# A change to a kernel

A Trainium2 kernel in raw Bass. Each change is traced through the code before it is run; then its result is given, and at the end why.

## The inputs

From the reference program:

~~~python
D_MODEL = 1024
BATCH = 1
SEQ = 512
DEPTH = 2
N_MIXERS = 2
CONV_CH = D_MODEL
CONV_KERNEL = 31
GMLP_CHUNK = 128
GMLP_GROUPS = 8
GMLP_DFF = 2 * D_MODEL
GMLP_HALF = GMLP_DFF // 2
GMLP_GROUP_CH = GMLP_HALF // GMLP_GROUPS
FFN_HIDDEN = 2816
FFN_CONV = 3
DEEPNORM_ALPHA = (2.0 * DEPTH) ** 0.25
DEEPNORM_BETA = (8.0 * DEPTH) ** -0.25
LN_EPS = 1e-5
N_CONV_LAYERS = (DEPTH + 1) // 2
N_GMLP_LAYERS = DEPTH // 2
kernel_name = "hybrid_conformer_gmlp_deepnorm"
_drawn_inputs = setup_inputs
def setup_inputs(seed: int = 0) -> dict:
    key = jax.random.key(seed)
    ks = iter(jax.random.split(key, 32))
    def nrm(shape, std):
        return jax.random.normal(next(ks), shape, jnp.float32) * std
    def xavier_out(shape):
        fan_in, fan_out = shape[-2], shape[-1]
        return nrm(shape, DEEPNORM_BETA * (2.0 / (fan_in + fan_out)) ** 0.5)
    na, nb, d = N_CONV_LAYERS, N_GMLP_LAYERS, D_MODEL
    inp = {}
    inp["x"] = nrm((BATCH, SEQ, d), 1.0)
    inp["conv_w_in"] = nrm((na, d, 2 * CONV_CH), d ** -0.5)
    inp["conv_b_in"] = nrm((na, 2 * CONV_CH), 0.02)
    inp["conv_w_dw"] = nrm((na, CONV_KERNEL, CONV_CH), CONV_KERNEL ** -0.5)
    inp["conv_b_dw"] = nrm((na, CONV_CH), 0.02)
    inp["conv_ln_g"] = 1.0 + nrm((na, CONV_CH), 0.05)
    inp["conv_ln_b"] = nrm((na, CONV_CH), 0.02)
    inp["conv_w_out"] = xavier_out((na, CONV_CH, d))
    inp["conv_b_out"] = nrm((na, d), 0.02)
    inp["gmlp_w_in"] = nrm((nb, d, GMLP_DFF), d ** -0.5)
    inp["gmlp_b_in"] = nrm((nb, GMLP_DFF), 0.02)
    inp["gmlp_ln_g"] = 1.0 + nrm((nb, GMLP_HALF), 0.05)
    inp["gmlp_ln_b"] = nrm((nb, GMLP_HALF), 0.02)
    inp["gmlp_w_s"] = nrm((nb, GMLP_GROUPS, GMLP_CHUNK, GMLP_CHUNK), 0.5 * GMLP_CHUNK ** -0.5)
    inp["gmlp_b_s"] = 1.0 + nrm((nb, GMLP_GROUPS, GMLP_CHUNK), 0.1)
    inp["gmlp_w_out"] = xavier_out((nb, GMLP_HALF, d))
    inp["gmlp_b_out"] = nrm((nb, d), 0.02)
    inp["ffn_w_up"] = nrm((DEPTH, d, 2 * FFN_HIDDEN), d ** -0.5)
    inp["ffn_b_up"] = nrm((DEPTH, 2 * FFN_HIDDEN), 0.02)
    inp["ffn_w_dw"] = nrm((DEPTH, FFN_CONV, 2 * FFN_HIDDEN), FFN_CONV ** -0.5)
    inp["ffn_b_dw"] = nrm((DEPTH, 2 * FFN_HIDDEN), 0.02)
    inp["ffn_w_down"] = xavier_out((DEPTH, FFN_HIDDEN, d))
    inp["ffn_b_down"] = nrm((DEPTH, d), 0.02)
    inp["norm1_g"] = 1.0 + nrm((DEPTH, d), 0.05)
    inp["norm1_b"] = nrm((DEPTH, d), 0.02)
    inp["norm2_g"] = 1.0 + nrm((DEPTH, d), 0.05)
    inp["norm2_b"] = nrm((DEPTH, d), 0.02)
    return inp
def setup_inputs(seed=0):
    import zlib
    import numpy as np
    out = dict(_drawn_inputs(seed))
    spreads = {}
    factors = {'conv_b_in': 8.0,
     'conv_b_dw': 6.127,
     'conv_ln_g': 4.127,
     'conv_ln_b': 8.0,
     'conv_b_out': 4.019,
     'gmlp_b_in': 8.0,
     'gmlp_ln_g': 8.0,
     'gmlp_ln_b': 42.643,
     'gmlp_b_out': 4.05,
     'ffn_b_up': 5.427,
     'ffn_b_dw': 5.555,
     'ffn_b_down': 2.798,
     'gmlp_b_s': 2.877}
    for name, (base, spread) in spreads.items():
        noise = np.random.default_rng([zlib.crc32(name.encode()), seed]).standard_normal(out[name].shape)
        drawn = base * np.exp(spread * noise) if base else spread * noise
        out[name] = __import__('jax').numpy.asarray(drawn.astype(out[name].dtype))
    for name, factor in factors.items():
        out[name] = (out[name] * factor).astype(out[name].dtype)
    return out
~~~

## The kernel

This version passes the check below. Parts that the changes do not touch are left out, as marked.

~~~python
import concourse.bass as bass
from concourse import mybir
P = 128
D = 1024
SEQ = 512
DEPTH = 2
NT = SEQ // P
KD = D // P
HID = 2816
KH = HID // P
KQ = KH // 2
HALF = 512
# ... lines 13 to 19 left out
UNIT = 1024
# ... lines 21 to 23 left out
U_CONV_OUT = U_CONV_IN + 2 * KD
# ... lines 25 to 38 left out
LEAD = 3
FIRST = 2
SLICE = 2
# ... lines 42 to 63 left out
BY_DMA = range(LEAD + 2, U_CONV_OUT + 2)
LO_DMAS = [[LEAD + 2], [LEAD + 3], [LEAD + 4]] + [[u, u + 1] for u in range(LEAD + 5, U_CONV_OUT, 2)] + [[U_CONV_OUT], [U_CONV_OUT + 1]]
LO_DMA = {u: d for d in LO_DMAS for u in d}
HCOLS = SEQ // 2
HALVES = [slice(0, HCOLS), slice(HCOLS, SEQ)]
HT = NT // 2
ROOT_AT = 8
# ... lines 71 to 77 stand in the diff
CHUNKS = (slice(0, S_TO // 2), slice(S_TO // 2, S_TO))
AHEAD = 4
SUMS_FROM, SUMS_OVER = 6, 34
SUM_DMAS = [6 * len(range(j, KQ, AHEAD)) + (KQ % 2 if j == (KQ - 1) % AHEAD else 0) for j in range(AHEAD)]
# ... lines 82 to 98 left out
def build_trunk(nc, x_tm_d, x_fm_d, weights_d, params_d, rows_d, spatial_d, out_d):
# ... lines 100 to 129 left out
    xh = place("xh", [P, KD, SEQ], f32r)
    xl = place("xl", [P, KD, SEQ], f32r)
# ... lines 132 to 149 left out
    made = place("made", [P, 8, KQ, HQ], f32, h0)
# ... lines 151 to 153 left out
    a11, a21, a12, a22 = [slot_of(made, i) for i in (2, 4, 5, 7)]
    a11h, a11l, a12h, a12l = [slot_of(parts, i) for i in (1, 0, 6, 3)]
    n5, n5h, n5l = slot_of(made, 4), slot_of(parts, 1), slot_of(parts, 4)
    s2, s2h, s2l = slot_of(made, 2), slot_of(parts, 6), slot_of(parts, 3)
    s4, s4h, s4l = slot_of(made, 5), slot_of(parts, 0), slot_of(parts, 5)
    v7, v7h, v7l = slot_of(made, 2), slot_of(parts, 1), slot_of(parts, 2)
    a22h, a22l = slot_of(parts, 6), slot_of(parts, 7)
    sum4h, sum4l, v2h, v2l = [parts[:, i, S_ROWS, :].rearrange("p k n -> p (k n)") for i in T_SLOTS]
# ... lines 162 to 168 stand in the diff
    p165 = [place(f"p165_{t}", [P, HALF], f32, h0 + o) for t, o in enumerate((33792, 35840))]
    at[0] = h0 + 8 * quarter
    assert at[0] <= nc.sbuf_usable_end, (at[0], nc.sbuf_usable_end)
    hend = at[0]
# ... lines 173 to 197 left out
    bh = place("bh", [P, UNIT], f32r, h0 + T_SLOTS[0] * slot_size + row2)
    bl = place("bl", [P, UNIT], f32r, h0 + T_SLOTS[1] * slot_size + row2)
    scaled_up = place("scaled_up", [P, D], f32, h0 + T_SLOTS[2] * slot_size + row2)
    squares_up = place("squares_up", [P, D], f32, h0 + T_SLOTS[3] * slot_size + row2)
# ... lines 202 to 215 left out
    ps = nc.alloc_psum_tensor("ps", [P, 8, 512], f32)
    sem = nc.alloc_semaphore
# ... lines 218 to 235 left out
    x_hi = sem("x_hi")
    x_lo = sem("x_lo")
# ... lines 238 to 278 left out
    t_sum = sem("t_sum")
    t_hi = sem("t_hi")
    t_lo = sem("t_lo")
    s_sum = sem("s_sum")
    s_hi = sem("s_hi")
    s_lo = sem("s_lo")
# ... lines 285 to 292 stand in the diff
    h_lo = sem("h_lo")
    w_copied = [sem(f"w_copied{i}") for i in range(KQ)]
    w_sum = [sem(f"w_sum{j}") for j in range(AHEAD)]
    a_sum = sem("a_sum")
    s4_sum = sem("s4_sum")
# ... lines 298 to 325 left out
    XC = X0 + 2 * KD
    XN = [XC + 2 * NT * (n + 1) for n in range(3)]
# ... lines 328 to 336 left out
    B0 = [0, 0, 4, 4]
    B1 = [4, 4, 0, 0]
    def split_at(u):
# ... lines 340 to 345 left out
        if u >= LATE:
            k = slice(2 * (u - LATE), 2 * (u - LATE) + 2)
            return xh[:, k, :].rearrange("p k n -> p (k n)"), xl[:, k, :].rearrange("p k n -> p (k n)")
# ... lines 349 to 378 left out
    def strassen_pair(u):
        for layer in range(DEPTH):
            i, c = divmod(u - U_UP[layer], 4)
            if S_FROM <= i < S_TO and c >= 2:
                return layer * NS + i - S_FROM, c
# ... lines 384 to 386 left out
    def quarter_of(x, k, t):
        return x[:, 4 * k:4 * k + 4, t * HQ:(t + 1) * HQ]
    def group(g):
        return slice(g * GROUP, min((g + 1) * GROUP, KQ))
    def products_at(n):
        return B0[n], B0[n] + 2, B1[n], B1[n] + 2, B0[n], B0[n] + 2, B1[n] + 2
# ... lines 393 to 403 left out
        for layer in range(DEPTH):
# ... lines 405 to 414 left out
    def _(eng):
# ... lines 416 to 423 left out
        for k in range(KD):
            if k % SLICE == 0:
                cols = slice(k * P, (k + SLICE) * P)
# ... lines 427 to 462 left out
    def _(eng):
# ... lines 464 to 477 left out
        eng.affine_select(out=ident[:, :], in_=ident[:, :], compare_op=ALU.not_equal, fill=1.0, base=0,
                          pattern=[[-1, P]], channel_multiplier=1).then_inc(const_ok, 1)
# ... lines 480 to 509 left out
        eng.affine_select(out=diagf[1][:, 0:n, :], in_=w, compare_op=ALU.is_equal, fill=0.0,
                          base=0, pattern=[[0, n], [-1, P]], channel_multiplier=1).then_inc(diag_p, 1)
# ... lines 512 to 542 left out
        first, second = slice(0, HALF), slice(HALF, UNIT)
# ... lines 544 to 583 left out
        def up_sums(layer):
            eng.wait_ge(x_lo, XN[2 * layer])
# ... lines 586 to 592 left out
        eng.affine_select(out=wsraw[:, :, :], in_=wsraw[:, :, :], compare_op=ALU.is_ge, fill=0.0,
                          base=0, pattern=[[0, GROUPS], [1, P]], channel_multiplier=-1).then_inc(ws_m, 1)
# ... lines 595 to 604 left out
        eng.tensor_scalar(veps[:, t:t + 1], sqs[:, t:t + 1], 1.0 / D, eps_gap, ALU.mult, ALU.subtract).then_inc(eps_ok, 1)
        root(k, t, 1)
    @block.scalar
    def _(eng):
        def his(units):
            for u in units:
                if u < UNITS:
                    wait_split(eng, u)
                    eng.wait_ge(raw_in[u % RAW], loads_of(u % RAW) + u // RAW * 16)
                    eng.activation(split_at(u)[0], raw[:, u % RAW, :], ACT.Copy).then_inc(w_hi, 1)
                    if u in BY_DMA:
                        eng.activation(split_at(u)[1], raw[:, u % RAW, :], ACT.Copy, scale=-1.0).then_inc(w_neg, 1)
# ... lines 617 to 625 left out
        for k in range(KD):
# ... lines 627 to 632 left out
            eng.activation(xh[:, k, :], xraw[:, k, :], ACT.Copy).then_inc(x_hi, 1)
# ... lines 634 to 636 left out
        def diagonals(j, taps):
            for q in taps:
                c = j * TAPS + PE_FROM[j] + q
                w = par[:, C_CDW_W + c:C_CDW_W + c + 1]
                if j < KD - 1:
                    if j > 2 and q < PE_TAPS[j - 2]:
                        eng.wait_ge(dw_pe, j - 2)
                    last = eng.activation(diagf[j % 2][:, q, :], ident[:, :], ACT.Copy, scale=w)
                else:
                    eng.wait_ge(dw_ok, 2)
                    eng.activation(diagh[:, q, :], ident[:, :], ACT.Copy, scale=w)
                    last = eng.activation(diagl[:, q, :], ident[:, :], ACT.Copy, scale=dwl[:, c:c + 1])
                diag_left[j] -= 1
                if diag_left[j] == 0:
                    last.then_inc(diag, 1)
        def begun(j, k, bank):
# ... lines 653 to 655 left out
            eng.activation(ps[:, bank, :], glu[:, j % 2, k:k + SEQ], ACT.Copy, scale=par[:, c:c + 1]).then_inc(own_ok, 1)
        def products(j, first, last):
            for i in range(first, last):
# ... lines 659 to 669 left out
                eng.activation(dst, glu[:, j % 2, k:k + SEQ], ACT.Copy, scale=par[:, c:c + 1]).then_inc(gp_prod, 1)
        def last_products(h, first, last):
            j = KD - 1
            for i in range(first, last):
# ... lines 674 to 687 left out
                eng.activation(dst, glu[:, j % 2, k:k + HCOLS], ACT.Copy, scale=par[:, c:c + 1]).then_inc(gp_prod, 1)
        def ct_out(j):
            eng.wait_ge(ct_pe, j + 1)
            eng.activation(ctm[:, :, j * P:(j + 1) * P],
                           ps[:, CT, :].rearrange("p (t n) -> p t n", t=NT), ACT.Copy).then_inc(ct_ok, 1)
        def last_ct_out(h):
            eng.wait_ge(ct_stat, h + 1)
            eng.activation(ctm[:, h * HT:(h + 1) * HT, D - P:D],
                           ps[:, CT, HALVES[h]].rearrange("p (t n) -> p t n", t=HT), ACT.Copy).then_inc(ct_ok, 1)
# ... lines 697 to 710 left out
        his([LEAD + 1, LEAD + 2])
        products(0, 4, 5)
        his([LEAD + 3])
# ... lines 714 to 716 left out
        his([LEAD + 4])
        for j in range(1, CHAINED):
# ... lines 719 to 724 left out
            if j == 2:
                eng.wait_ge(bo1_in, 16)
                eng.activation(brow[:, :], brow[:, :], ACT.Copy, scale=1.0 / ALPHA).then_inc(bo1_ok, 1)
# ... lines 728 to 733 left out
            his([2 * j + LEAD + 3])
            products(j, GP_TAPS[j] - 1, GP_TAPS[j])
            if j + 1 < CHAINED:
                his([2 * j + LEAD + 4])
# ... lines 738 to 752 left out
        eng.activation(gluh[:, 1, PAD:CW], glu[:, 1, PAD:CW], ACT.Copy).then_inc(glu_hi, 1)
# ... lines 754 to 757 left out
        his([U_CONV_OUT + 1])
        ct_out(KD - 2)
        last_products(1, 4, LAST_GP[1])
        his([U_CONV_OUT + 2])
        last_ct_out(0)
        ahead = {3: U_CONV_OUT + 3, 11: U_CONV_OUT + 4, 13: U_CONV_OUT + 5, 15: U_CONV_OUT + 6}
        for i in range(2 * KD):
            h, k = divmod(i, KD)
            eng.wait_ge(zt, i + 1)
            if i >= 2:
                eng.wait_ge(x_lo, X0 + i - 1)
# ... lines 769 to 771 left out
            eng.activation(xh[:, k, HALVES[h]], slb[:, i % 2, HALVES[h]], ACT.Copy).then_inc(x_hi, 1)
            if i == 6:
                last_ct_out(1)
            if i in ahead:
                his([ahead[i]])
        his(range(U_CONV_OUT + 7, U_UP0 + 2))
        eng.wait_ge(res0_ok, 16 * NT)
        row(brow[:, :], R_BO2, bo_in)
        def squared(n, t):
            eng.wait_ge(mean_ok, n * NT + t + 1)
            eng.activation(squares_at[n][:, :], res[:, t, :], ACT.Square, bias=negm[:, t:t + 1],
                           accum_out=sqs[:, t:t + 1]).then_inc(sq_ok, 1)
        def block_hi(n, t, q):
# ... lines 785 to 790 stand in the diff
                    block_hi(n, t - 1, 0)
                squared(n, t)
# ... lines 793 to 798 stand in the diff
                block_hi(n, NT - 1, 0)
                block_hi(n, NT - 1, 1)
        def ffn_up(layer, u0, bank0):
            first_tap = PAD_TAPS * (layer + 1) + 2 * LATER * KH * layer
            slot0 = IN_RING.index(u0 + RING) % RING
            if layer == 0:
                eng.wait_ge(tapb_ok, 2)
            other = 4 - bank0
            x_bank, y_bank = ps[:, bank0 + 3, 0:HQ], ps[:, bank0 + 2, 0:HQ]
            z_second = ps[:, other + 1, 0:HQ]
            two, three = [(slot0 + c) % RING for c in (2, 3)]
            raw2, raw3 = [(u0 + c) % RAW for c in (2, 3)]
            m0 = layer * NS - S_FROM
            pads = ((gpad, g_in), (vpad, v_in))
            in_banks = (ps[:, other + 2, :], ps[:, other + 3, :])
            in_sbuf = (gacc[:, :], vacc[:, :])
            def ahead(i, c):
                slot, part = (slot0 + c + LEAD) % RING, (u0 + c + LEAD) % RAW
                eng.wait_ge(w_used, i * 4 + (u0 + c + LEAD - RING + 1))
                eng.wait_ge(raw_in[part], i * 16 + loads_of(part) + 16 * ((u0 + c + LEAD) // RAW))
                eng.activation(wh[:, slot, :], raw[:, part, :], ACT.Copy).then_inc(w_hi, 1)
# ... lines 820 to 839 left out
            def high(i, q):
                eng.wait_ge(pr, i * 2 + (q + layer * KH + 1))
                h, f = ((a11h, a11), (a12h, a12))[q]
                eng.activation(h[:, bass.ds(i, 1), :], f[:, bass.ds(i, 1), :], ACT.Copy).then_inc(h_hi, 1)
            def regular(i, split, accs, last=False):
                for q in range(2):
                    split(2 * q)
                    started(i, q, 0, accs)
                    split(2 * q + 1)
                    started(i, q, 1, accs)
                    gate(i, q, accs)
                if last:
                    for q in range(2):
                        high(i, q)
            def kept(v, t, bank):
                eng.activation(held[v][t], bank, ACT.Copy).then_inc(snap, 1)
            def second(i):
                eng.wait_ge(raw_in[raw3], i * 16 + loads_of(raw3) + 16 * ((u0 + 3) // RAW))
                eng.activation(v2h, raw[:, raw3, HALF:UNIT], ACT.Copy).then_inc(w_hi, 1)
            def token_parts(js):
                for j in js:
                    eng.wait_ge(t_sum, T_SUMS * layer + T_ENDS[j])
                    eng.activation(t_h[j], t_f[j], ACT.Copy).then_inc(t_hi, 1)
            def strassen(i, more, between=None):
                eng.wait_ge(w_used, i * 4 + u0)
                eng.wait_ge(s_sum, i * 4 + (4 * m0 + 2))
                eng.activation(wh[:, three, :], raw[:, raw3, :], ACT.Copy).then_inc(s_hi, 1)
                eng.wait_ge(s_sum, i * 4 + (4 * m0 + 3))
                eng.activation(sum2h[:, :], raw[:, raw2, 0:HALF], ACT.Copy).then_inc(s_hi, 1)
                eng.wait_ge(s_sum, i * 4 + (4 * m0 + 4))
                eng.activation(sum4h, raw[:, raw2, HALF:UNIT], ACT.Copy).then_inc(s_hi, 1)
                started(i, 0, 0, in_banks)
                if between:
                    between()
                ahead(i, 1)
                started(i, 0, 1, in_banks)
                eng.wait_ge(st_pe, i * 5 + (5 * m0 + 1))
                kept(0, 0, x_bank)
                gate(i, 0, in_banks)
                ahead(i, 2)
# ... lines 880 to 883 left out
                ahead(i, 3)
# ... lines 885 to 888 left out
                products_read(i, 1)
                for v, (buf, signal) in enumerate(pads):
                    eng.wait_ge(st_rd, i * 4 + (4 * m0 + 2 * v + 2))
                    eng.activation(in_banks[v], buf[:, FPAD:], ACT.Identity, scale=par[:, bass.ds(newest_at(i, 1, v), 1)],
# ... lines 893 to 905 stand in the diff
                    eng.wait_ge(pr, 2 * S_TO + layer * KH)
                if c in (1, 3):
# ... lines 908 to 914 stand in the diff
                strassen(i, True)
            strassen(S_TO - 1, False)
            regular(KQ - 1, highs, in_sbuf, True)
        def ffn_down(layer, n, u0, rows):
            def hi_of(to, of, g):
                eng.activation(to[:, group(g), :], of[:, group(g), :], ACT.Copy).then_inc(a_hi, 1)
            for i in range(3 * KQ):
                his([u0 + LEAD + i])
                if i == ROWS_AT:
                    rows()
                if i == KQ:
                    eng.wait_ge(c_rd, READS * layer + R_P1 + 2)
                    eng.activation(p16[:, :, :], ps[:, B0[n]:B0[n] + 2, :], ACT.Copy).then_inc(u_ok, 1)
# ... lines 928 to 945 left out
            if n == 3:
                eng.wait_ge(norm_in, 32 * 4)
                eng.wait_ge(q_ok, 4 * DEPTH)
                eng.activation(ps[:, GROW_BANK:GROW_BANK + 2, :], grow[:, :].rearrange("p (b n) -> p b n", b=2),
                               ACT.Copy).then_inc(grow_ok, 1)
            his([u0 + 3 * KQ + 3])
            if n == 3:
                his([u0 + 3 * KQ + 4, u0 + 3 * KQ + 5])
            squared(n, 0)
            if n < 3:
                his([u0 + 3 * KQ + 4])
            eng.wait_ge(sq_ok, n * NT + 1)
            squared(n, 1)
            if n < 3:
                his([u0 + 3 * KQ + 5])
                his([U_GV, U_GV + 1])
                block_hi(n, 0, 0)
                block_hi(n, 0, 1)
                his([U_GV + 2, U_GV + 3])
# ... lines 965 to 999 left out
        for h in range(2):
            for t in range(NT):
                eng.wait_ge(v_ev, h * NT + t + 1)
                eng.activation(vtm[:, t, h * HALF:(h + 1) * HALF], vtm[:, t, h * HALF:(h + 1) * HALF], ACT.Gelu).then_inc(v_gelu, 1)
                if h == 0:
                    his([U_GV + 4 + t])
            if h == 0:
                row(glb[:, :], R_GLB, gm_in)
                his(range(U_GU, U_GU + LEAD))
        his([U_GU + LEAD])
        eng.wait_ge(ws_m, 1)
        eng.activation(wsp[:, :, 0, :], wsraw[:, :, :], ACT.Copy).then_inc(ws_hi, 1)
# ... lines 1012 to 1014 left out
        for j in range(KD - 1):
            gelu_u(j)
            his([U_GU + 4 + j])
            if j < NT:
                eng.wait_ge(v_n, j + 1)
                eng.activation(vh[:, j, :], vtm[:, j, :], ACT.Copy).then_inc(v_hi, 1)
        eng.wait_ge(res_ok, NT)
        row(brow[:, :], R_BO4, bo_in)
        for g in range(GROUPS):
# ... lines 1024 to 1026 left out
            eng.activation(xh[:, g, :], uu[:, g, :], ACT.Copy).then_inc(us_hi, 1)
            if g == 0:
                gelu_u(KD - 1)
            if g == 1:
                his([U_GOUT + 3])
            if g % 2 and g >= 3:
                his([U_GOUT + 4 + (g - 3) // 2])
# ... lines 1034 to 1038 left out
    def _(eng):
        def los(units):
            for u in units:
                if u < UNITS:
                    wait_split(eng, u)
                    eng.wait_ge(w_hi, u + 1)
                    h, l = split_at(u)
                    eng.tensor_tensor(l, raw[:, u % RAW, :], h.bitcast(f32), ALU.subtract).then_inc(w_lo, 1)
# ... lines 1047 to 1054 left out
        for k in range(KD):
# ... lines 1056 to 1064 left out
            eng.tensor_tensor(xl[:, k, :], xraw[:, k, :], xh[:, k, :].bitcast(f32), ALU.subtract).then_inc(x_lo, 1)
# ... lines 1066 to 1068 left out
        eng.tensor_tensor(dwl[:, :], par[:, C_CDW_W:C_CDW_W + KD * TAPS], dwh[:, :].bitcast(f32), ALU.subtract).then_inc(dw_ok, 1)
# ... lines 1070 to 1075 left out
        def gated_low(j):
            eng.wait_ge(glu_hi, j + 2 - KD)
            eng.tensor_tensor(glul[:, j % 2, PAD:CW], glu[:, j % 2, PAD:CW], gluh[:, j % 2, PAD:CW].bitcast(f32),
                              ALU.subtract).then_inc(glu_lo, 1)
# ... lines 1080 to 1134 left out
        for bank in SIXTH:
# ... lines 1136 to 1141 left out
        eng.scalar_tensor_tensor(out=cbuf[:, j % 2, :], in0=gsum[:, j % 2, :], scalar=par[:, c:c + 1],
                                 in1=ps[:, CHAIN[j % 2], :], op0=ALU.add, op1=ALU.add).then_inc(conv_c, 1)
# ... lines 1144 to 1164 left out
        def normalized(h, part):
            for t in range(h * HT, (h + 1) * HT):
                c = ctm[:, t, ZC_PARTS[part] * P:ZC_PARTS[part + 1] * P]
                eng.tensor_scalar(c, c, mv[:, t, 0:1], rstd[:, t:t + 1], ALU.subtract, ALU.mult).then_inc(zc, 1)
        def own_taps(h):
# ... lines 1170 to 1183 left out
            half = gsum[:, j % 2, HALVES[h]]
            for part in own:
                n = stat(eng.tensor_tensor(half, part, half, ALU.add))
# ... lines 1187 to 1200 left out
        ahead = {2: U_CONV_OUT + 2, 4: U_CONV_OUT + 3, 11: U_CONV_OUT + 4, 13: U_CONV_OUT + 5, 15: U_CONV_OUT + 6}
        for i in range(2 * KD):
            h, k = divmod(i, KD)
            eng.wait_ge(x_hi, X0 + i + 1)
            eng.tensor_tensor(xl[:, k, HALVES[h]], slb[:, i % 2, HALVES[h]], xh[:, k, HALVES[h]].bitcast(f32),
                              ALU.subtract).then_inc(x_lo, 1)
# ... lines 1207 to 1222 left out
            if i in ahead:
                los([ahead[i]])
        los(range(U_CONV_OUT + 7, U_UP0 + 2))
        def half_sum(n, t, h):
            r = res[:, t, h * HALF:(h + 1) * HALF]
            bank = (B1 if h else B0)[n] + t
# ... lines 1229 to 1239 left out
        def second_half(n, t, u_end):
# ... lines 1241 to 1255 left out
            last = n == 3 and t == NT - 1
            for c in ((slice(0, HALF), slice(HALF, D)) if last else (slice(0, D),)):
                eng.scalar_tensor_tensor(out=res[:, t, c], in0=scaled_at[n][:, c], scalar=rstd[:, t:t + 1], in1=brow_n[:, c],
                                         op0=ALU.mult, op1=ALU.add).then_inc(x_ok, 1)
        def block_lo(n, t):
            for q in range(2):
                eng.wait_ge(x_hi, XC + n * 2 * NT + 2 * t + q + 1)
                eng.tensor_tensor(xl[:, 4 * q:4 * q + 4, t * P:(t + 1) * P],
                                  ps[:, B0[n] + 2 * (t % 2) + q, :].rearrange("p (k n) -> p k n", k=4),
                                  xh[:, 4 * q:4 * q + 4, t * P:(t + 1) * P].bitcast(f32), ALU.subtract).then_inc(x_lo, 1)
        def norm(n, u_end):
            for t in range(NT):
                second_half(n, t, u_end)
                if n < 3 and t in (0, 2):
                    los([EARLY[n] + 2 + t // 2])
# ... lines 1271 to 1277 left out
        def low_row(layer, q):
            eng.wait_ge(h_hi, KH * layer + KH - 1 + q)
            h, l, f = ((a11h, a11l, a11), (a12h, a12l, a12))[q]
            row = slice(KQ - 1, KQ)
            eng.tensor_tensor(l[:, row, :], f[:, row, :], h[:, row, :].bitcast(f32), ALU.subtract).then_inc(h_lo, 1)
        def low_rows(layer, k):
            rows = CHUNKS[k]
            eng.wait_ge(h_hi, layer * KH + S_TO * (k + 1))
            for l, f, h in ((a11l, a11, a11h), (a12l, a12, a12h)):
                eng.tensor_tensor(l[:, rows, :], f[:, rows, :], h[:, rows, :].bitcast(f32), ALU.subtract).then_inc(h_lo, S_TO // 2)
        def second_difference(layer, first, last, done):
            eng.wait_ge(a_sum, 2 * KQ * layer + done)
            rows = slice(first, last)
            eng.tensor_tensor(s2[:, rows, :], n5[:, rows, :], a11[:, rows, :], ALU.subtract).then_inc(a_sum, last - first)
        def ffn_up(layer, u0, bank0):
            slot0 = IN_RING.index(u0 + RING) % RING
            first_tap = PAD_TAPS * (layer + 1) + 2 * LATER * KH * layer
            eng.wait_ge(x_ok, (2 * layer + 1) * NT)
            eng.memset(gpad[:, 0:FPAD], 0.0).then_inc(tap, PAD_TAPS // 2)
# ... lines 1297 to 1302 stand in the diff
            raw2, raw3 = [(u0 + c) % RAW for c in (2, 3)]
            m0 = layer * NS - S_FROM
            pads = ((gpad, g_in), (vpad, v_in))
            in_banks = (ps[:, other + 2, :], ps[:, other + 3, :])
            in_sbuf = (gacc[:, :], vacc[:, :])
            def ahead(i, c):
                slot, part = (slot0 + c + LEAD) % RING, (u0 + c + LEAD) % RAW
                eng.wait_ge(w_hi, i * 4 + (u0 + c + LEAD + 1))
                eng.tensor_tensor(wl[:, slot, :], raw[:, part, :], wh[:, slot, :].bitcast(f32), ALU.subtract).then_inc(w_lo, 1)
# ... lines 1312 to 1321 left out
            def product(i, q, accs):
                eng.wait_ge(tap, i * 4 * LATER + (first_tap + 2 * LATER * q + 2 * LATER))
                eng.wait_ge(gs, i * 2 + (q + layer * KH + 1))
                both = made[:, 2:5:2, bass.ds(i, 1), :] if q == 0 else made[:, 5:8:2, bass.ds(i, 1), :]
                eng.tensor_tensor(both.rearrange("p s o n -> p s (o n)"), gacc[:, :].rearrange("p (s n) -> p s n", s=2),
                                  accs[1].rearrange("p (s n) -> p s n", s=2), ALU.mult).then_inc(pr, 1)
            def difference(i):
                eng.wait_ge(pr, i * 2 + (layer * KH + 2))
                eng.tensor_tensor(n5[:, bass.ds(i, 1), :], a21[:, bass.ds(i, 1), :], a22[:, bass.ds(i, 1), :],
                                  ALU.subtract).then_inc(a_sum, 1)
            def regular(i, split, accs):
                for q in range(2):
                    split(2 * q)
                    taps(i, q, 0, accs)
                    split(2 * q + 1)
                    taps(i, q, 1, accs)
                    product(i, q, accs)
                difference(i)
# ... lines 1340 to 1344 left out
            def second(i):
                eng.wait_ge(w_hi, i * 4 + (u0 + 4))
                eng.tensor_tensor(v2l, raw[:, raw3, HALF:UNIT], v2h.bitcast(f32), ALU.subtract).then_inc(w_lo, 1)
            a, b = raw[:, raw2, :], raw[:, raw3, :]
            q11, q12, q21, q22 = a[:, 0:HALF], a[:, HALF:UNIT], b[:, 0:HALF], b[:, HALF:UNIT]
            def first_sums(i):
                eng.wait_ge(w_lo, i * 4 + (u0 + 4 - len(BY_DMA)))
                eng.tensor_tensor(q22, q21, q22, ALU.add).then_inc(s_sum, 1)
                eng.tensor_tensor(q21, q11, q21, ALU.subtract).then_inc(s_sum, 1)
            def second_sums(i):
                eng.wait_ge(s_sum, i * 4 + (4 * m0 + 2))
# ... lines 1356 to 1373 stand in the diff
                    eng.wait_ge(t_hi, 4 * layer + n + 1)
                    eng.tensor_tensor(t_l[j], t_f[j], t_h[j].bitcast(f32), ALU.subtract).then_inc(t_lo, 1)
            def strassen(i, more, between=None):
                for n, (l, f, h) in enumerate(((wl[:, three, :], b, wh[:, three, :]), (sum2l[:, :], q11, sum2h[:, :]), (sum4l, q12, sum4h))):
                    eng.wait_ge(s_hi, i * 3 + (3 * m0 + n + 1))
                    eng.tensor_tensor(l, f, h.bitcast(f32), ALU.subtract).then_inc(s_lo, 1)
                taps(i, 0, 0, in_banks)
                if between:
                    between()
                ahead(i, 1)
                taps(i, 0, 1, in_banks)
                product(i, 0, in_banks)
                ahead(i, 2)
# ... lines 1387 to 1389 left out
                ahead(i, 3)
# ... lines 1391 to 1401 left out
                if more:
                    second_sums(i + 1)
                taps(i, 1, 0, in_banks)
                taps(i, 1, 1, in_banks)
# ... lines 1406 to 1425 stand in the diff
                strassen(i, True)
            strassen(S_TO - 1, False)
            def last_tiles(c):
                ahead(KQ - 1, c)
                if c == 2:
                    low_rows(layer, 0)
            regular(KQ - 1, last_tiles, in_sbuf)
# ... lines 1433 to 1439 left out
        def centred(n, t):
# ... lines 1441 to 1451 left out
            eng.scalar_tensor_tensor(out=scaled_of(n, t, slice(0, D)), in0=res[:, t, :], scalar=negm[:, t:t + 1], in1=g,
                                     op0=ALU.add, op1=ALU.mult).then_inc(nrm, 1)
        def normed(n, t):
            eng.wait_ge(nrm, n * NT + t + 1)
            eng.wait_ge(rstd_ok, ROOTS + n * NT + t + 1 + (NT if n >= 2 else 0))
            last = n == 3 and t == NT - 1
            for c in ((slice(0, HALF), slice(HALF, D)) if last else (slice(0, D),)):
                eng.scalar_tensor_tensor(out=res[:, t, c], in0=scaled_of(n, t, c), scalar=rstd[:, t:t + 1], in1=brow_n[:, c],
                                         op0=ALU.mult, op1=ALU.add).then_inc(x_ok, 1)
        def ffn_down(layer, n, u0):
# ... lines 1462 to 1470 left out
            def shared_sum(t):
                r12, r22 = res[:, t, HALF:D], res[:, NT // 2 + t, HALF:D]
                r21 = res[:, NT // 2 + t, 0:HALF]
                for r, part, op in ((r12, p165[t][:, :], ALU.subtract), (r22, p165[t][:, :], ALU.subtract), (r21, p16[:, t, :], ALU.add)):
                    eng.scalar_tensor_tensor(out=r, in0=r, scalar=ALPHA, in1=part, op0=ALU.mult, op1=op).then_inc(q_add, 1)
            def lo_of_part(to, of, high, g, at):
                eng.wait_ge(a_hi, at + 1)
                eng.tensor_tensor(to[:, group(g), :], of[:, group(g), :], high[:, group(g), :].bitcast(f32),
                                  ALU.subtract).then_inc(a_lo, 1)
            for i in range(3 * KQ):
# ... lines 1481 to 1485 left out
                if i == 2:
                    eng.wait_ge(h_lo, (layer + 1) * KH)
                    second_difference(layer, 0, S_TO // 2, KQ)
                if i == 3:
                    second_difference(layer, S_TO // 2, KQ, S_TO // 2 + KQ)
# ... lines 1491 to 1495 left out
                if i == 3 * KQ - 1:
                    if n == 3:
                        los([u0 + LEAD + i])
# ... lines 1499 to 1506 left out
                if n < 3 or i < 3 * KQ - 1:
                    los([u0 + LEAD + i])
                else:
                    los([u0 + LEAD + i + 1])
# ... lines 1511 to 1514 left out
                if i == 2 * KQ:
                    eng.wait_ge(w_used, u0 + 2 * KQ)
                    eng.wait_ge(u_ok, layer + 1)
                    for t in range(NT // 2):
                        eng.tensor_tensor(p16[:, t, :], ps[:, p6 + t, :], p16[:, t, :], ALU.add).then_inc(q_ok, 1)
                        eng.wait_ge(q_ok, 4 * layer + 2 * t + 1)
                        eng.tensor_tensor(p165[t][:, :], p16[:, t, :], ps[:, p5 + t, :], ALU.subtract).then_inc(q_ok, 1)
# ... lines 1522 to 1547 left out
            if n == 3:
# ... lines 1549 to 1570 left out
                eng.tensor_scalar(gap, shift, negm[:, NT - 1:NT], None, ALU.subtract).then_inc(last_v, 1)
                eng.wait_ge(last_v, 3)
                eng.scalar_tensor_tensor(out=eps_gap, in0=gap, scalar=gap, in1=eps_half, op0=ALU.mult,
                                         op1=ALU.subtract).then_inc(last_v, 1)
# ... lines 1575 to 1609 left out
        for h in range(2):
            for t in range(NT):
# ... lines 1612 to 1615 left out
                cols = slice(h * HALF, (h + 1) * HALF)
                eng.tensor_tensor(vtm[:, t, cols], ps[:, 4 - 4 * h + t, :], gvrow[:, cols], ALU.add).then_inc(v_ev, 1)
# ... lines 1618 to 1633 left out
        for t in range(NT):
# ... lines 1635 to 1643 left out
            eng.tensor_tensor(vl[:, t, :], vtm[:, t, :], vh[:, t, :].bitcast(f32), ALU.subtract).then_inc(v_lo, 1)
            if t == 0:
                eng.wait_ge(ws_hi, 1)
                eng.tensor_tensor(wsp[:, :, 1, :], wsraw[:, :, :], wsp[:, :, 0, :].bitcast(f32), ALU.subtract).then_inc(ws_lo, 1)
# ... lines 1648 to 1664 left out
        for g in range(GROUPS):
            eng.wait_ge(us_hi, g + 1)
            eng.tensor_tensor(xl[:, g, :], uu[:, g, :], xh[:, g, :].bitcast(f32), ALU.subtract).then_inc(us_lo, 1)
# ... lines 1668 to 1679 left out
    def _(eng):
        def up(w, bank, cols=slice(0, SEQ), tiles=range(KD)):
# ... lines 1682 to 1695 left out
        def down_by_k(u0, n, bank, st_h, st_l, k0, kn, before=None):
# ... lines 1697 to 1705 left out
        def down_by_block(u0, n, bank, st_h, st_l, k0, kn, after, before=None):
# ... lines 1707 to 1725 left out
        def first_units():
            for k in range(KD):
                s, cols = k // SLICE, slice(k * P, (k + 1) * P)
# ... lines 1729 to 1734 left out
                for u in range(FIRST):
                    eng.matmul(ps[:, u, :], wh[:, u, cols], xh[:, k, :], start=(k == 0), stop=False)
# ... lines 1737 to 1741 left out
                for u in range(FIRST):
                    eng.matmul(ps[:, u, :], wl[:, u, cols], xh[:, k, :], start=False, stop=False)
                eng.wait_ge(x_lo, k + 1)
                for u in range(FIRST):
                    mm = eng.matmul(ps[:, u, :], wh[:, u, cols], xl[:, k, :], start=False, stop=(k == KD - 1))
# ... lines 1747 to 1818 left out
        last_taps(0, {11: lambda: to_tm(KD - 2)})
        last_taps(1, {3: lambda: last_to_tm(0), 15: lambda: to_fm(0), 17: lambda: to_fm(1)})
        def block_fm(n, t):
            eng.wait_ge(x_ok, n * NT + t + 1)
# ... lines 1823 to 1828 stand in the diff
                    mm = eng.transpose(ps[:, B0[n] + 2 * (t % 2) + q, k * P:(k + 1) * P],
                                       res[:, t, (4 * q + k) * P:(4 * q + k + 1) * P], ident[:, :])
                mm.then_inc(xt, 1)
        def after(n):
            def f(t):
# ... lines 1834 to 1836 left out
        def wait_x(n, t):
            eng.wait_ge(x_lo, XC + n * 2 * NT + 2 * (t + 1))
# ... lines 1839 to 1844 left out
        for i in range(2 * KD):
# ... lines 1846 to 1851 left out
            eng.wait_ge(x_lo, X0 + i + 1)
            for t in range(h * HT, (h + 1) * HT):
                mm = down(u, c, t, 0, xh, xl, k, k == 0, k == KD - 1)
# ... lines 1855 to 1858 left out
        down_by_block(U_CONV_OUT + 4, 4, 4, xh, xl, 0, KD, after(0))
        def ffn(layer, n, u_up, u_down):
            mid = SEQ // 2
            wait_x(n - 1, 1)
            for c in range(3):
# ... lines 1864 to 1866 left out
                up(split_at(u_up + c), B1[n - 1] + c, slice(0, mid))
            wait_x(n - 1, NT - 1)
            for c in range(4):
                eng.wait_ge(*lo_of(u_up + c))
                up(split_at(u_up + c), B1[n - 1] + c, slice(mid if c < 3 else 0, SEQ)).then_inc(w_used, 1)
            slot0 = IN_RING.index(u_up + RING) % RING
            bank0, other = B1[n - 1], B0[n - 1]
            x_bank, y_bank = ps[:, bank0 + 3, 0:HQ], ps[:, bank0 + 2, 0:HQ]
            z_first, z_second = ps[:, other, 0:HQ], ps[:, other + 1, 0:HQ]
            m0 = layer * NS - S_FROM
            two, three = [(slot0 + c) % RING for c in (2, 3)]
            b11, b21, b22 = [[quarter_of(x, k, t) for x in (xh, xl)] for k, t in ((0, 0), (1, 0), (1, 1))]
            b_t = [(t_h[j], t_l[j]) for j in range(4)]
            first, second = slice(0, HALF), slice(HALF, UNIT)
            def regular_unit(i, c):
                eng.wait_ge(w_lo, i * 4 + (u_up + c + 1 - len(BY_DMA)))
                eng.wait_ge(v_in if c % 2 else g_in, i * 2 + (KH * layer + c // 2 - 1))
                slot = (slot0 + c) % RING
                up((wh[:, slot, :], wl[:, slot, :]), bank0 + c).then_inc(w_used, 1)
# ... lines 1886 to 1892 left out
            def strassen_units(i, begins=False):
                eng.wait_ge(w_lo, i * 4 + (u_up + 3 - len(BY_DMA)))
                eng.wait_ge(v_in, i * 2 + KH * layer)
                part(x_bank, wh[:, two, first], wl[:, two, first], b11, True).then_inc(st_pe, 1)
                part(z_first, wh[:, two, second], wl[:, two, second], b21, True).then_inc(w_used, 1)
# ... lines 1898 to 1906 left out
                    eng.wait_ge(t_lo, 4 * layer + 4)
                part(z_second, v2h, v2l, b_t[3], True).then_inc(st_pe, 1)
                eng.wait_ge(s_lo, i * 3 + (3 * m0 + 3))
                eng.wait_ge(snap, i * 4 + (4 * m0 + 2))
# ... lines 1911 to 1919 stand in the diff
            with eng.Fori(S_FROM + 1, S_TO) as i:
                for c in range(2):
                    regular_unit(i, c)
                strassen_units(i)
            for c in range(4):
                regular_unit(KQ - 1, c)
            p1, p2, p5, p6, p3, p7, p4 = products_at(n)
            read = READS * layer
            def product(u, c, bank, h, l, i, first, last):
                w_h, w_l = split_at(u)
                cols = slice(c * HALF, (c + 1) * HALF)
                for t in range(NT // 2):
                    s_h, s_l = h[:, i, t * P:(t + 1) * P], l[:, i, t * P:(t + 1) * P]
                    eng.matmul(ps[:, bank + t, :], s_h, w_h[:, cols], start=first, stop=False)
                    eng.matmul(ps[:, bank + t, :], s_h, w_l[:, cols], start=False, stop=False)
                    mm = eng.matmul(ps[:, bank + t, :], s_l, w_h[:, cols], start=False, stop=last)
                return mm
            for i in range(KQ):
                eng.wait_ge(*lo_of(u_down + i))
                eng.wait_ge(h_lo, layer * KH + (2 * KQ - 1 if i == KQ - 1 else S_TO if i < S_TO // 2 else 2 * S_TO))
                product(u_down + i, 0, p1, a11h, a11l, i, i == 0, i == KQ - 1)
                eng.wait_ge(h_lo, layer * KH + (2 * KQ if i == KQ - 1 else S_TO if i < S_TO // 2 else 2 * S_TO))
# ... lines 1942 to 1963 left out
            def fourth(i, tiles):
                u = u_down + 3 * KQ + i // 2
                h, l = split_at(u)
                cols = slice(i % 2 * HALF, (i % 2 + 1) * HALF)
# ... lines 1968 to 1970 left out
                for t in tiles:
                    s_h, s_l = a22h[:, i, t * P:(t + 1) * P], a22l[:, i, t * P:(t + 1) * P]
                    eng.matmul(ps[:, p4 + t, :], s_h, h[:, cols], start=(i == 0), stop=False)
                    eng.matmul(ps[:, p4 + t, :], s_h, l[:, cols], start=False, stop=False)
                    mm = eng.matmul(ps[:, p4 + t, :], s_l, h[:, cols], start=False, stop=(i == KQ - 1))
# ... lines 1976 to 2003 left out
        down_by_block(U_GV, 4, 4, xh, xl, 0, KD, last_block, lambda t: wait_x(1, t))
        down_by_k(U_GV + 4, 4, 0, xh, xl, 0, KD)
# ... lines 2006 to 2033 left out
        down_by_k(U_GOUT, 4, 4, xh, xl, 0, KD, gated)
        down_by_block(U_GOUT + 4, 4, 0, xh, xl, 0, KD, after(2))
# ... lines 2036 to 2050 left out
    for layer in range(DEPTH):
# ... lines 2052 to 2086 left out
~~~

## The check

Each version is built for the chip and then run in the instruction-level simulator with its race detector on. The run must end, and the outputs must be finite and agree with the reference within bounds. A version can fail by a data race, a semaphore race, a deadlock, NaN or inf, wrong values, a read of memory that it has not written, or a refusal by the build. The simulator fills memory that was never written with NaN and refuses most reads of bytes that still belong to an earlier tile. The race detector takes semaphore waits and drains, with what follows from them, as order. Queue order serves between TensorE's matmuls and transposes, except in the row-tile case below; on another engine it does not order a compute instruction's write after an earlier compute instruction's read, whatever the distance. It also counts as data races, when nothing orders them, two engines on one PSUM bank and 32-partition quadrant, reads included; two matmuls from different row tiles of one tiling mode into one bank and quadrant; and two Pool instructions in which different Q7 cores both read or both write the same 16 partitions, the cores being counted from each operand's start partition. A wait on an engine's compute instruction covers its earlier compute instructions. Most reads of SBUF or PSUM bytes last written under another tensor's name are refused, padding included.

## Change 1, to the kernel above

~~~diff
--- before.py
+++ after.py
@@ -71,7 +71,7 @@
 HALF_AT = 2
 FIFTH_AT = (3, KD + 1)
 HQ = SEQ // 2
-S_FROM, S_TO = 2, 10
+S_FROM, S_TO = 1, 10
 NS = S_TO - S_FROM
 T_SLOTS = (0, 1, 3, 6)
 S_ROWS, TF_ROWS, TH_ROWS = slice(0, 2), slice(2, 6), slice(6, 10)
@@ -162,7 +162,7 @@
     t_f = [made[:, i, TF_ROWS, :] for i in T_SLOTS]
     t_l = [parts[:, i, TF_ROWS, :] for i in T_SLOTS]
     t_h = [parts[:, i, TH_ROWS, :] for i in T_SLOTS]
-    t_part = [made[:, i, TH_ROWS, :] for i in T_SLOTS]
+    x_f = [made[:, i, TH_ROWS, :] for i in T_SLOTS[2:]]
     (g_first, g_second), (v_first, v_second) = [[made[:, i, KQ - 1, :] for i in pair] for pair in (T_SLOTS[:2], T_SLOTS[2:])]
     held = ((g_first, g_second), (v_first, v_second))
     p16 = place("p16", [P, 2, HALF], f32, s0 + 8192)
@@ -285,8 +285,9 @@
     st_pe = sem("st_pe")
     snap = sem("snap")
     st_rd = sem("st_rd")
-    T_SUMS = 10
-    T_ENDS = (3, 5, 10, 7)
+    x_kept = sem("x_kept")
+    T_SUMS = 6
+    T_ENDS = (2, 4, 6, 5)
     gs = sem("gs")
     pr = sem("pr")
     h_hi = sem("h_hi")
@@ -785,6 +786,9 @@
             eng.wait_ge(xt, 2 * (n * NT + t) + q + 1)
             eng.activation(xh[:, 4 * q:4 * q + 4, t * P:(t + 1) * P],
                            ps[:, B0[n] + 2 * (t % 2) + q, :].rearrange("p (k n) -> p k n", k=4), ACT.Copy).then_inc(x_hi, 1)
+        def block_kept(n, t, q):
+            eng.activation(x_f[q][:, :, t * P:(t + 1) * P],
+                           ps[:, B0[n] + 2 * (t % 2) + q, :].rearrange("p (k n) -> p k n", k=4), ACT.Copy).then_inc(x_kept, 1)
         def norm(n):
             for t in range(NT):
                 if n < 3 and t > 0:
@@ -793,6 +797,9 @@
                 if n < 3:
                     if t > 0:
                         block_hi(n, t - 1, 1)
+                    if 0 < t <= NT // 2:
+                        block_kept(n, t - 1, 0)
+                        block_kept(n, t - 1, 1)
                     if t in (0, 2):
                         his([EARLY[n] + 2 + t // 2])
             if n < 3:
@@ -893,13 +900,13 @@
                                    bias=par[:, bass.ds(column(i, 1, v) + C_FDW_B, 1)]).then_inc(signal, 1)
                 gate(i, 1, in_banks)
             def first_strassen(c):
-                ahead(S_FROM - 1, c)
+                if c:
+                    his([u0 + c + LEAD])
                 if c == 0:
                     eng.wait_ge(bo_in, 16 * (2 * layer + 1))
                     eng.activation(brow[:, :], brow[:, :], ACT.Copy, scale=1.0 / ALPHA).then_inc(br_ok, 1)
                 if c == 3:
                     second(S_FROM)
-                    token_parts((0, 1))
             def highs(c):
                 ahead(KQ - 1, c)
                 if c == 1:
@@ -908,7 +915,7 @@
                     rows = CHUNKS[c // 2]
                     for h, f in ((a11h, a11), (a12h, a12)):
                         eng.activation(h[:, rows, :], f[:, rows, :], ACT.Copy).then_inc(h_hi, S_TO // 2)
-            regular(0, lambda c: his([u0 + c + LEAD] if c else []), in_banks)
+            token_parts((0, 1))
             regular(S_FROM - 1, first_strassen, in_banks)
             strassen(S_FROM, True, lambda: token_parts((3, 2)))
             with eng.Fori(S_FROM + 1, S_TO - 1) as i:
@@ -1297,6 +1304,18 @@
             eng.memset(vpad[:, 0:FPAD], 0.0).then_inc(tap, PAD_TAPS // 2)
             eng.wait_ge(tap, first_tap)
             other = 4 - bank0
+            half = NT // 2
+            eng.wait_ge(x_kept, NT * (layer + 1))
+            for j, q, f, needs in ((0, 0, x_f[0], 0), (1, 1, t_f[0], 2)):
+                for t in range(half):
+                    cols = slice(t * P, (t + 1) * P)
+                    if needs:
+                        eng.wait_ge(t_sum, T_SUMS * layer + t + 1)
+                    eng.tensor_tensor(t_f[j][:, :, cols], ps[:, other + 2 * t + q, :].rearrange("p (k n) -> p k n", k=4),
+                                      f[:, :, cols], ALU.subtract).then_inc(t_sum, 1)
+            eng.wait_ge(t_sum, T_SUMS * layer + 4)
+            eng.tensor_tensor(t_f[3], x_f[1], t_f[1], ALU.subtract).then_inc(t_sum, 1)
+            eng.tensor_tensor(t_f[2], t_f[1], x_f[0], ALU.subtract).then_inc(t_sum, 1)
             x_bank, y_bank = ps[:, bank0 + 3, 0:HQ], ps[:, bank0 + 2, 0:HQ]
             z_first = ps[:, other, 0:HQ]
             two, three = [(slot0 + c) % RING for c in (2, 3)]
@@ -1356,18 +1375,6 @@
                 eng.tensor_tensor(q11, q22, q11, ALU.subtract).then_inc(s_sum, 1)
                 eng.wait_ge(s_sum, i * 4 + (4 * m0 + 3))
                 eng.tensor_tensor(q12, q12, q11, ALU.subtract).then_inc(s_sum, 1)
-            b11, b21, b12, b22 = [[quarter_of(x, k, t).bitcast(f32) for x in (xh, xl)] for k, t in ((0, 0), (1, 0), (0, 1), (1, 1))]
-            token_sums = ((t_f[0], b12[0], b11[0], ALU.subtract, 0), (t_part[0], b12[1], b11[1], ALU.subtract, 0),
-                          (t_f[0], t_f[0], t_part[0], ALU.add, 2),
-                          (t_f[1], b22[0], t_f[0], ALU.subtract, 3), (t_f[1], t_f[1], b22[1], ALU.add, 4),
-                          (t_f[3], b21[0], t_f[1], ALU.subtract, 5), (t_f[3], t_f[3], b21[1], ALU.add, 6),
-                          (t_f[2], b22[0], b12[0], ALU.subtract, 0), (t_part[2], b22[1], b12[1], ALU.subtract, 0),
-                          (t_f[2], t_f[2], t_part[2], ALU.add, 9))
-            def token_sum(first, last):
-                for out, a, b, op, needs in token_sums[first:last]:
-                    if needs:
-                        eng.wait_ge(t_sum, T_SUMS * layer + needs)
-                    eng.tensor_tensor(out, a, b, op).then_inc(t_sum, 1)
             def token_parts(ns):
                 for n in ns:
                     j = (0, 1, 3, 2)[n]
@@ -1406,20 +1413,14 @@
                 product(i, 1, in_banks)
                 difference(i)
             def first_strassen(c):
-                ahead(S_FROM - 1, c)
-                if c == 0:
-                    token_sum(8, 10)
+                if c:
+                    los([u0 + c + LEAD])
+                if c in (1, 2):
+                    token_parts((c - 1,))
                 if c == 3:
                     second(S_FROM)
                     first_sums(S_FROM)
                     second_sums(S_FROM)
-                    token_parts((0, 1))
-            def first_tiles(c):
-                if c:
-                    los([u0 + c + LEAD])
-                token_sum(2 * c, 2 * c + 2)
-            eng.wait_ge(x_lo, XN[2 * layer])
-            regular(0, first_tiles, in_banks)
             regular(S_FROM - 1, first_strassen, in_banks)
             strassen(S_FROM, True, lambda: token_parts((2, 3)))
             with eng.Fori(S_FROM + 1, S_TO - 1) as i:
@@ -1823,6 +1824,8 @@
             for q in range(2):
                 if t >= 2:
                     eng.wait_ge(x_lo, XC + n * 2 * NT + 2 * (t - 2) + q + 1)
+                    if n != 1:
+                        eng.wait_ge(x_kept, n // 2 * NT + 2 * (t - 2) + q + 1)
                 elif t == 0 and q == 0:
                     eng.wait_ge(mean_ok, n * NT + 1)
                 for k in range(4):
@@ -1911,9 +1914,6 @@
                 part(y_bank, sum4h, sum4l, b22, False).then_inc(st_pe, 1)
                 eng.wait_ge(snap, i * 4 + (4 * m0 + 3))
                 part(x_bank, wh[:, three, first], wl[:, three, first], b_t[2], False).then_inc(w_used, 1)
-            with eng.Fori(1, S_FROM) as i:
-                for c in range(4):
-                    regular_unit(i, c)
             for c in range(2):
                 regular_unit(S_FROM, c)
             strassen_units(S_FROM, True)
~~~

### Trace

1. Hunks in order.
- `S_FROM` 2→1, so `NS` 8→9.
- `t_part` (`made` slots 0, 1, 3, 6, rows 6:10) goes; `x_f` names `made` slots 3 and 6, rows 6:10.
- New semaphore `x_kept`; `T_SUMS` 10→6, `T_ENDS` (2, 4, 6, 5).
- ScalarE: `block_kept` copies `ps[:, B0[n] + 2 * (t % 2) + q, :]` to `x_f[q]`, called in `norm` at t = 1, 2.
- ScalarE: `first_strassen` takes `his`; `token_parts((0, 1))` moves ahead of unit 0; `regular(0, ...)` is folded in.
- VectorE: six token sums at the head of `ffn_up`, four of them reading PSUM `other + 2 * t + q`.
- VectorE: `token_sums`, `first_tiles` and the `x_lo` wait go; `los` and `token_parts` move.
- TensorE: `block_fm` waits on `x_kept` for n != 1; the loop `Fori(1, S_FROM)` goes.

2. Trip counts. Before: units 0 and 1 regular, 2 to 9 Strassen, 10 regular. After: unit 0 regular, 1 Strassen, `Fori(2, 9)`, 9, then 10. The removed TensorE loop would be `Fori(1, 1)`, which is empty. `m0 = layer * 9 - 1` makes i = 1 in layer 0 wait for `s_sum` 4*1 - 4 + 2 = 2, the first pair. In layer 1, m0 = 8 gives 4 + 32 + 2 = 38, after 36 increments. The bases agree.

3. Unit 0's lookahead. `his([u0 + c + LEAD])` for c = 1, 2, 3, with matching `los`, covers what the old unit 0 did. `strassen(1)` then calls `ahead(1, c)`. No unit is split twice or skipped.

4. Token algebra. Banks after the four blocks: tile 2 sits in other + 0, 1 and tile 3 in other + 2, 3. With `x_f[0]` = b11 and `x_f[1]` = b21: t_f[0] = b12 - b11. t_f[1] = b22 - t_f[0]. t_f[3] = b21 - t_f[1]. t_f[2] = t_f[1] - b11 = b22 - b12. All four equal the removed sums. Both operands cover [P, 4, 128], and only one comes from PSUM, which the PSUM page of the Trainium skill requires of a VectorE instruction.

5. `t_sum` counts. t_f[0] gives 1 and 2, t_f[1] waits for 1 and 2 and gives 3 and 4, the wait for 4 follows, t_f[3] gives 5 and t_f[2] gives 6. `T_ENDS` in index order is (2, 4, 6, 5), which matches. Layer 1 starts at 6.

6. Does `t_h` overwrite `x_f` too early, if `parts` shares the bytes of `made`? `t_h[3]` (slot 6, rows 6:10) waits for 5, after the only read of `x_f[1]`. `t_h[2]` (slot 3) waits for 6, after the last read of `x_f[0]`. That order holds. The names also match: `x_f` is written and read through `made`.

7. Could accumulators or TensorE overwrite banks other + 0 to 3 before the sums read them? ScalarE's `token_parts((0, 1))` waits for `t_sum` 4 before it starts writing `in_banks` (other + 2, + 3). TensorE's `z_first` waits for `v_in`, which belongs to unit 0; its increment is left out, but the pad it announces belongs after that wait. The four sums come after `block_lo(n, 3)`, if that closes `norm`, so the last `x_hi` is covered.

8. Other tenants of slots 3 and 6. `scaled_up` and `squares_up` start at `row2` and fill 4 rows; with `row2` at two rows they end at row 6, below `x_f`. The value of `row2` and the conv and gMLP placements are left out. `p165` starts at 33792 = 3 * 11264 and fills rows 0:4 of slot 3, in a later phase.

9. `x_kept` counts. Layer 0: t = 1 and 2 each call two copies, total 4; VectorE waits for 4, then 8. `block_fm(0, 2)` waits for 1 and 2, `block_fm(0, 3)` for 3 and 4; for n = 2 it is 5 to 8. Deadlock? `block_fm(n, 3)` already waited on `x_lo` of block 1, which needs `block_hi(n, 1, 1)`; the new copies stand directly behind that, with only `xt` waits already met. No cycle arises.

10. PSUM neighbours of `block_kept`. ScalarE's order at t = 1 is `block_hi(n, 0, 0)`, `squared(n, 1)`, `block_hi(n, 0, 1)`, `block_kept(n, 0, 0)`, `block_kept(n, 0, 1)`. For n = 0 the copies read banks 0 and 1. VectorE's `block_lo(0, 0)` reads the same banks, all quadrants: `ps[:, B0[n] + 2 * (t % 2) + q, :]`, after only `eng.wait_ge(x_hi, XC + n * 2 * NT + 2 * t + q + 1)`. That wait is met by `block_hi`, before the kept copy completes.

11. Does anything order the pair the other way? `block_kept` contains no wait, and nothing between it and `block_hi(n, 0, 1)` waits on VectorE's `x_lo`. VectorE's first printed wait on `x_kept` is in `ffn_up`, after all of `block_lo`. TensorE's new wait orders only the later transpose. So bank 1 can be read by ScalarE (`block_kept(0, 0, 1)`) and VectorE (`block_lo(0, 0)`, q = 1) together. The PSUM page of the Trainium skill says read against read on one bank and quadrant raises a collision too, and the check counts it.

12. Could an indirect wait cover it? At t = 2, ScalarE's `his([EARLY[n] + 3])` follows the copies of block 1, and VectorE's `los` waits for that `w_hi`; a `block_lo(n, 1)` placed after it would be covered. At t = 1 there is no `his`. `block_lo(n, 0)` is covered only if it is called after VectorE waits on something past `block_kept(n, 0, 1)`, such as `squared(n, 2)`. A wait for `squared(n, 1)` is too early. The lines of `norm` that call `block_lo` are left out, so this placement is not proved.

13. Weighing. Counts, algebra and slot reuse hold. The riskiest access is ScalarE's second PSUM read in `block_kept`: the printed waits leave it unordered with `block_lo` on the same bank, and only an unusually late `block_lo` call would save it. The forecast is a data race by PSUM bank conflict, first met in the norm before layer 0's FFN.

Verdict before the run: it fails with a data race (chance of passing: 32 in 100).

### Result

The version failed with a data race.

~~~text
PsumBankConflict: PSUM bank conflict (core 0): Activation READ(ps) and the earlier DVE READ(ps) both use PSUM bank 0, partitions 0-31, and nothing orders them: the earlier instruction is DVE instruction #251 and engine Activation is only synchronized with DVE instructions through #249.
Prior Instruction I-3805 : DVE TensorTensor wait:S[x_hi]>=25 out=[dt.float32r@xl_64_set:[[4096, 128], [512, 4], [1, 128]]] in=[dt.float32@ps_set:[[4096, 128], [1, 512]], dt.float32@xh_63_set:[[4096, 128], [512, 4], [1, 128]]] op=AluOpType.subtract  update:S[x_lo]++1
Current Instruction I-1900 : ACT Activation out=[dt.float32@made_78_set+9984:[[22528, 128], [256, 4], [1, 128]]] in=[dt.float32@ps_set:[[4096, 128], [1, 512]], 0, 1, 0] func=ActivationFunctionType.Copy  update:S[x_kept]++1
~~~

## Trying a fix

Steps 10 and 11 found it: Activation's `made_78_set` write is `block_kept(0, 0, 0)`; DVE #251, waiting for `x_hi` 25, is `block_lo(0, 0)`. Activation knows DVE only through #249. The copy needs an `x_lo` wait, placed so that no new wait cycle arises.

~~~diff
--- before.py
+++ after.py
@@ -788,4 +788,5 @@
                            ps[:, B0[n] + 2 * (t % 2) + q, :].rearrange("p (k n) -> p k n", k=4), ACT.Copy).then_inc(x_hi, 1)
         def block_kept(n, t, q):
+            eng.wait_ge(x_lo, XC + n * 2 * NT + 2 * t + q + 1)
             eng.activation(x_f[q][:, :, t * P:(t + 1) * P],
                            ps[:, B0[n] + 2 * (t % 2) + q, :].rearrange("p (k n) -> p k n", k=4), ACT.Copy).then_inc(x_kept, 1)
@@ -798,7 +799,7 @@
                     if t > 0:
                         block_hi(n, t - 1, 1)
-                    if 0 < t <= NT // 2:
-                        block_kept(n, t - 1, 0)
-                        block_kept(n, t - 1, 1)
+                    if t >= NT // 2:
+                        block_kept(n, t - NT // 2, 0)
+                        block_kept(n, t - NT // 2, 1)
                     if t in (0, 2):
                         his([EARLY[n] + 2 + t // 2])
~~~

Each kept copy now follows the `block_lo` read of its bank. Moving the copies to t = 2 and 3 keeps block 1's wait behind `his` at t = 2, and `block_fm(n, 2)` and `block_fm(n, 3)` still follow their copies. The count of four per norm stays. The remaining risks are left-out `block_lo` calls and earlier tenants of `x_f`, so passing is likelier than not. Chance of passing: 66 in 100.

The patched version passed the check.

The run confirms that the added `x_lo` wait orders all the kept copies and that no wait cycle arises; it was not run on a chip. This cures the fault. ScalarE gives up copying a bank beside `block_lo`, and each block is kept one tile later. The need for the move to t = 2 and 3 is not proven. The printed lines show no other copy to mend.

## Why change 1 failed

The rule that decides the case comes from the check and the PSUM page: two engines may not use one bank and 32-partition quadrant unordered, reads included. Before the change `block_hi` was ScalarE's only printed read of a transposed block in the norm. VectorE's subtraction waited for its `x_hi`, and TensorE's next transpose into the bank waited for `x_lo`.

A chip would be harmed if the reads overlap: the PSUM page measured ScalarE-read with VectorE-read raising the error, with mostly wrong data for the readers (this kernel: not run).

The trace in hindsight. The forecast was right. Step 10 decided it, by setting `block_kept` beside `block_lo(0, 0)` behind the same `x_hi` increment and naming banks 0 and 1. Step 11 found no wait back to VectorE; it spelled out bank 1, while the message names bank 0, the q = 0 pair of the same fault. The result settles step 12's open doubt: the unseen call of `block_lo` does not come late enough to order the pair. Steps 7, 8 and 12 rested on left-out lines, and step 13's "unusually late `block_lo` call" was a guess. The patched version keeps the counts and sums of steps 2 to 5.

To carry over. When a change adds a second ScalarE read of a PSUM bank whose first read releases a VectorE read, look for an order between the new read and VectorE's, either way round: a wait on VectorE's completion before the new read, or a wait in VectorE that covers the new read too. If ScalarE is made to wait, check that nothing which VectorE needs first, such as a split, stands behind that wait on ScalarE's queue.
